# Reordering the tail of the layer-0 FFN: last down projections per token tile, residual, normalisation and hand-over to QKV

A Trainium2 kernel in raw Bass, reviewed for correctness before it was run.

## The reference

~~~python
import math
import jax, jax.numpy as jnp
from jax import lax
import numpy as np
D_MODEL = 1024
BATCH = 1
SEQ = 256
DEPTH = 2
N_MIXERS = 2
N_EVEN = (DEPTH + 1) // 2
N_ODD = DEPTH // 2
N_MOD = 6
POOL_WINDOWS = (2, 4, 8, 16)
N_POOL_GROUPS = len(POOL_WINDOWS)
POOL_GROUP_DIM = D_MODEL // N_POOL_GROUPS
N_HEADS = 8
HEAD_DIM = D_MODEL // (2 * N_HEADS)
V_HEAD_DIM = 2 * HEAD_DIM
LAMBDA_VEC_INIT_STD = 0.1
N_BUCKETS = 32
MAX_DISTANCE = 128
Q_BLOCK = 128
D_FF = ((8 * D_MODEL // 3 + 255) // 256) * 256
N_EXPERTS = 8
TOP_K = 2
D_FF_EXPERT = 7 * D_MODEL // 2
EPS = 1e-6
kernel_name = "hybrid_pool_diffattn_moe_trunk"
def rms_norm(x, g):
    xf = x.astype(jnp.float32)
    y = xf * lax.rsqrt(jnp.mean(xf * xf, axis=-1, keepdims=True) + EPS)
    return (y * g.astype(jnp.float32)).astype(x.dtype)
def pool_mixer(h, w_grp, scale):
    B, S, D = h.shape
    hf = h.reshape(B, S, N_POOL_GROUPS, POOL_GROUP_DIM).astype(jnp.float32)
    cs = jnp.cumsum(hf, axis=1)
    count = jnp.arange(1, S + 1, dtype=jnp.float32)
    outs = []
    for g, w in enumerate(POOL_WINDOWS):
        csg = cs[:, :, g]
        lag = jnp.pad(csg, ((0, 0), (w, 0), (0, 0)))[:, :S]
        mean = (csg - lag) / jnp.minimum(count, float(w))[None, :, None]
        outs.append(mean - hf[:, :, g])
    pooled = jnp.stack(outs, axis=2).astype(h.dtype)
    mixed = jnp.einsum('bsgc,gce->bsge', pooled, w_grp)
    return mixed.reshape(B, S, D) * scale
def rel_bucket(q_pos, k_pos):
    n = jnp.maximum(q_pos[:, None] - k_pos[None, :], 0)
    max_exact = N_BUCKETS // 2
    nf = jnp.maximum(n, 1).astype(jnp.float32)
    large = max_exact + (jnp.log(nf / max_exact) / math.log(MAX_DISTANCE / max_exact)
                         * (N_BUCKETS - max_exact)).astype(jnp.int32)
    large = jnp.minimum(large, N_BUCKETS - 1)
    return jnp.where(n < max_exact, n, large)
def diff_attention(h, w_qkv, w_o, subln_g, lam_vecs, rel_bias, lambda_init):
    B, S, D = h.shape
    q, k, v = jnp.split(h @ w_qkv, 3, axis=-1)
    q = q.reshape(B, S, N_HEADS, 2, HEAD_DIM) * (HEAD_DIM ** -0.5)
    k = k.reshape(B, S, N_HEADS, 2, HEAD_DIM)
    v = v.reshape(B, S, N_HEADS, V_HEAD_DIM)
    lv = lam_vecs.astype(jnp.float32)
    lam = jnp.exp(jnp.sum(lv[0] * lv[1])) - jnp.exp(jnp.sum(lv[2] * lv[3])) + lambda_init
    n_blk = S // Q_BLOCK
    q_blocks = q.reshape(B, n_blk, Q_BLOCK, N_HEADS, 2, HEAD_DIM).transpose(1, 0, 2, 3, 4, 5)
    k_pos = jnp.arange(S)
    def attend(args):
        q_blk, blk = args
        q_pos = blk * Q_BLOCK + jnp.arange(Q_BLOCK)
        bias = rel_bias[rel_bucket(q_pos, k_pos)].astype(jnp.float32).transpose(2, 0, 1)
        s = jnp.einsum('bqhcd,bkhcd->bhcqk', q_blk, k).astype(jnp.float32) + bias[None, :, None]
        s = jnp.where(k_pos[None, :] <= q_pos[:, None], s, -jnp.inf)
        p = jax.nn.softmax(s, axis=-1)
        a = p[:, :, 0] - lam * p[:, :, 1]
        return jnp.einsum('bhqk,bkhe->bqhe', a.astype(v.dtype), v)
    o = lax.map(attend, (q_blocks, jnp.arange(n_blk)))
    o = o.transpose(1, 0, 2, 3, 4).reshape(B, S, N_HEADS, V_HEAD_DIM)
    o = rms_norm(o, subln_g) * (1.0 - lambda_init)
    return o.reshape(B, S, D) @ w_o
def swiglu(t, w_gu, w_down):
    g, u = jnp.split(t @ w_gu, 2, axis=-1)
    return (jax.nn.silu(g) * u) @ w_down
def moe_swiglu(h, w_router, w_gu, w_down):
    B, S, D = h.shape
    t = h.reshape(-1, D)
    logits = (t @ w_router).astype(jnp.float32)
    top_val, top_idx = lax.top_k(logits, TOP_K)
    top_w = jax.nn.softmax(top_val, axis=-1)
    gates = jnp.sum(jax.nn.one_hot(top_idx, N_EXPERTS, dtype=jnp.float32) * top_w[..., None], axis=1)
    out = jnp.zeros_like(t)
    for e in range(N_EXPERTS):
        out = out + gates[:, e:e + 1].astype(t.dtype) * swiglu(t, w_gu[e], w_down[e])
    return out.reshape(B, S, D)
def setup_inputs(seed: int = 0) -> dict:
    key = jax.random.key(seed)
    ks = jax.random.split(key, 17)
    f32 = jnp.float32
    D = D_MODEL
    nrm = lambda k, shape, fan_in: jax.random.normal(k, shape, f32) * (fan_in ** -0.5)
    return {
        "x": jax.random.normal(ks[0], (BATCH, SEQ, D), f32),
        "c": jax.random.normal(ks[1], (BATCH, D), f32),
        "w_mod": nrm(ks[2], (DEPTH, D, N_MOD * D), D) * 0.5,
        "b_mod": 0.01 * jax.random.normal(ks[3], (DEPTH, N_MOD * D), f32),
        "norm_g": 1.0 + 0.05 * jax.random.normal(ks[4], (DEPTH, 4, D), f32),
        "pool_w": nrm(ks[5], (N_EVEN, N_POOL_GROUPS, POOL_GROUP_DIM, POOL_GROUP_DIM), POOL_GROUP_DIM),
        "pool_scale": 1.0 + 0.1 * jax.random.normal(ks[6], (N_EVEN, D), f32),
        "w_qkv": nrm(ks[7], (N_ODD, D, 3 * D), D),
        "w_o": nrm(ks[8], (N_ODD, D, D), D),
        "subln_g": 1.0 + 0.05 * jax.random.normal(ks[9], (N_ODD, V_HEAD_DIM), f32),
        "lambda_vecs": LAMBDA_VEC_INIT_STD * jax.random.normal(ks[10], (N_ODD, 4, HEAD_DIM), f32),
        "rel_bias": 0.5 * jax.random.normal(ks[11], (N_BUCKETS, N_HEADS), f32),
        "ffn_w_gu": nrm(ks[12], (N_EVEN, D, 2 * D_FF), D),
        "ffn_w_down": nrm(ks[13], (N_EVEN, D_FF, D), D_FF),
        "w_router": nrm(ks[14], (N_ODD, D, N_EXPERTS), D),
        "moe_w_gu": nrm(ks[15], (N_ODD, N_EXPERTS, D, 2 * D_FF_EXPERT), D),
        "moe_w_down": nrm(ks[16], (N_ODD, N_EXPERTS, D_FF_EXPERT, D), D_FF_EXPERT),
    }
def reference(x, c, w_mod, b_mod, norm_g, pool_w, pool_scale, w_qkv, w_o, subln_g,
              lambda_vecs, rel_bias, ffn_w_gu, ffn_w_down, w_router, moe_w_gu, moe_w_down):
    mod_all = jnp.einsum('bd,lde->lbe', jax.nn.silu(c), w_mod) + b_mod[:, None]
    for i in range(DEPTH):
        j = i // 2
        shift1, scale1, gate1, shift2, scale2, gate2 = jnp.split(mod_all[i], N_MOD, axis=-1)
        h = rms_norm(x, norm_g[i, 0]) * (1.0 + scale1[:, None]) + shift1[:, None]
        if i % N_MIXERS == 0:
            y = pool_mixer(h, pool_w[j], pool_scale[j])
        else:
            lambda_init = 0.8 - 0.6 * math.exp(-0.3 * i)
            y = diff_attention(h, w_qkv[j], w_o[j], subln_g[j], lambda_vecs[j], rel_bias, lambda_init)
        x = x + gate1[:, None] * rms_norm(y, norm_g[i, 1])
        h = rms_norm(x, norm_g[i, 2]) * (1.0 + scale2[:, None]) + shift2[:, None]
        if i % 2 == 0:
            y = swiglu(h, ffn_w_gu[j], ffn_w_down[j])
        else:
            y = moe_swiglu(h, w_router[j], moe_w_gu[j], moe_w_down[j])
        x = x + gate2[:, None] * rms_norm(y, norm_g[i, 3])
    return x
_drawn_inputs = setup_inputs
def setup_inputs(seed=0):
    import zlib
    import numpy as np
    out = dict(_drawn_inputs(seed))
    spreads = {}
    factors = {}
    for name, (base, spread) in spreads.items():
        noise = np.random.default_rng([zlib.crc32(name.encode()), seed]).standard_normal(out[name].shape)
        drawn = base * np.exp(spread * noise) if base else spread * noise
        out[name] = __import__('jax').numpy.asarray(drawn.astype(out[name].dtype))
    for name, factor in factors.items():
        out[name] = (out[name] * factor).astype(out[name].dtype)
    return out
~~~

## The kernel before

This version passed the check below.

Parts that the change does not touch are left out, as marked.

~~~python
import math
from contextlib import ExitStack
import numpy as np
import concourse.bass as bass
from concourse import mybir
from concourse.alu_op_type import AluOpType as ALU
ACT = mybir.ActivationFunctionType
AX_X = mybir.AxisListType.X
F32 = mybir.dt.float32
F32R = mybir.dt.float32r
BF16 = mybir.dt.bfloat16
I32 = mybir.dt.int32
U32 = mybir.dt.uint32
P = 128
D = 1024
S = 256
T = S // P
KC = D // P
EPS = 1e-6
N_MOD = 6
WINDOWS = (2, 4, 8, 16)
NH = 8
HD = 64
N_BUCKETS = 32
MAX_DISTANCE = 128
FF = 2816
NE = 8
FE = 3584
LAMBDA_INIT = 0.8 - 0.6 * math.exp(-0.3 * 1)
NEG = -3.0e38
RAW = 6
SPL = 3
UNIT = 2048
FC = 256
NCF = FF // FC
FCE = 512
NCE = FE // FCE
MRING = 6
HEAD = [(g, pair) for g in (1, 0, 2, 4) for pair in range(4)]
FFN_MODS = [[], [(1, 0, 0), (1, 0, 1)], [(1, 0, 2), (1, 0, 3)], [(1, 1, 0), (1, 1, 1)], [(1, 1, 2), (1, 1, 3)],
            [(0, 5, 0), (0, 5, 1)], [(0, 5, 2), (0, 5, 3)], [(1, 2, 0), (1, 2, 1)], [(1, 2, 2), (1, 2, 3), (1, 3, 0)],
            [(1, 3, 1), (1, 3, 2), (1, 3, 3)]]
QKV_MODS = [[], [(1, 4, 0), (1, 4, 1)], [(1, 4, 2), (1, 4, 3)], [(1, 5, 0), (1, 5, 1)], [(1, 5, 2), (1, 5, 3)], []]
QKV_ORDER = (4, 0, 1, 2, 3, 5)
R_FFN, Q_FFN = len(HEAD), 0
# ... lines 46 to 51 left out
FFN_STEPS, R_LAST_DOWN, Q_LAST_DOWN, N_QKV_MODS = ffn_steps()
R_QKV, Q_QKV = R_LAST_DOWN + 1, Q_LAST_DOWN + 1
R_GROUP = [R_QKV + 2 * g + sum(len(m) for m in QKV_MODS[:g]) for g in range(6)]
R_WO, Q_WO = R_GROUP[5] + 2, Q_QKV + 12
R_MOE, Q_MOE = R_WO + 4, Q_WO + 4
STEP = 6
EXPERT_UNITS = STEP * NCE
PRE = 4
assert EXPERT_UNITS % RAW == 0 and EXPERT_UNITS % MRING == 0
ROW = [[0, 1, 2, 3, 4, 5], [6, 0, 1, 2, 3, 4]]
ROW_ORDER = [[2, 5], [2, 3, 4, 5]]
ROW_BANK = [[None, None, 0, None, None, 2], [None, None, 0, 6, 0, 6]]
ROW_GAIN = {2: 1, 4: 2, 5: 3}
def gain_loads(i):
    return 16 * (i // 2 if i % 2 else i // 2 - 2)
Y2, X3 = (10, 12), (11, 13)
SCATTER = ((0, 0, 0), (1, 0, 7), (0, 1, 1), (1, 1, 6))
def row_rank(l, g):
    return sum(len(order) for order in ROW_ORDER[:l]) + ROW_ORDER[l].index(g) + 1
def done_rank(l, g):
    return sum((b % 3 == 0) == (g % 3 == 0)
               for a in range(l + 1) for b in ROW_ORDER[a] if row_rank(a, b) <= row_rank(l, g))
def shape_constants():
    consts = np.zeros((P, 5, P), np.float32)
    consts[:, 0] = np.eye(P)
    consts[:, 1] = 1.0
    consts[:, 2] = np.triu(np.ones((P, P)), 1)
    consts[:, 3] = np.arange(P)[None, :]
    consts[:, 4] = np.eye(P)[::-1]
    pool = np.zeros((P, len(WINDOWS), S + P), np.float32)
    for g, w in enumerate(WINDOWS):
# ... lines 83 to 99 left out
def build_trunk(nc, x, c, w_mod, b_mod, norm_g, pool_w, pool_scale, w_qkv, w_o, subln_g, lambda_vecs,
                rel_bias, ffn_w_gu, ffn_w_down, w_router, moe_w_gu, moe_w_down,
                consts_in, pool_in, onehot_in, out):
    bias_dram = nc.dram_tensor("bias_by_distance", (NH, S + P), F32, kind="Internal").ap()
    h_dram = nc.dram_tensor("expert_input", (S, D), F32, kind="Internal").ap()
    acc_dram = [nc.dram_tensor(f"expert_sum{i}", (S + P, D), F32, kind="Internal").ap() for i in range(2)]
    with ExitStack() as ctx:
        def sb(name, shape, dt=F32):
            return ctx.enter_context(nc.sbuf_tensor(name, shape, dt))
        def sem(name):
            return ctx.enter_context(nc.semaphore(name))
        def early(name, shape, dt=F32):
            return before_experts.enter_context(nc.sbuf_tensor(name, shape, dt))
        sb("pad0", [P, 32])
        raw = sb("raw", [P, RAW, UNIT])
        with ExitStack() as at_first:
            at_first.enter_context(nc.sbuf_tensor("shift_pad", [P, 2 * UNIT], F32))
            shift_w = at_first.enter_context(nc.sbuf_tensor("shift_w", [P, 4, UNIT], F32))
# ... lines 118 to 139 left out
        posm = sb("posm", [P, T, NE])
        gates = sb("gates", [P, T, NE + 1])
        numbers = sb("numbers", [P, 4])
        plan = sb("plan", [P, 4])
        slot_gate = sb("slot_gate", [P, 1])
        from_token = sb("from_token", [P, 1], I32)
        to_token = sb("to_token", [P, 1], I32)
        flag = sb("flag", [P, 1], I32)
        cols = sb("cols", [P, 9, KC])
        modc = sb("modc", [P, 5, KC])
        ident, ones, before, slots, reverse = (consts[:, i, :] for i in range(5))
        thi3 = thi[:, :].rearrange("p (k s) -> p k s", k=KC)
        tlo3 = tlo[:, :].rearrange("p (k s) -> p k s", k=KC)
        ghi = thi[:, 0:D].rearrange("p (k s) -> p k s", k=KC)
        glo = tlo[:, 0:D].rearrange("p (k s) -> p k s", k=KC)
        sg = tmp[:, 0:512]
        actf = tmp[:, 512:1024]
        sel = tmp[:, 1024:1280].rearrange("p (t s) -> p t s", t=T)
        selg = tmp[:, 1280:1536].rearrange("p (t s) -> p t s", t=T)
        selg_t = tmp[:, 1536:1792]
        rt = tmp[:, 1792:2304]
        logits = rt[:, 0:16].rearrange("p (t e) -> p t e", t=T)
        top = rt[:, 16:32].rearrange("p (t e) -> p t e", t=T)
        idx_f = rt[:, 48:64].rearrange("p (t e) -> p t e", t=T)
        oh = [rt[:, 64 + 16 * i:80 + 16 * i].rearrange("p (t e) -> p t e", t=T) for i in range(2)]
        mask = rt[:, 96:112].rearrange("p (t e) -> p t e", t=T)
        w2 = rt[:, 112:120]
        cnt = rt[:, 120:124]
        diff = rt[:, 124:126]
        top_idx = sb("top_idx", [P, T, 8], U32)
        sb("pad1", [P, 28])
# ... lines 171 to 212 left out
        ps = ctx.enter_context(nc.psum_tensor("ps", [P, 8, 512], F32))
        def bank(b, n=512):
            return ps[:, b, 0:n]
        VALUE_BANK = (5, 5, 5, 5, 5, 6, 7, 5)
# ... lines 217 to 565 left out
        def _(act):
            def high(r, q, rounds=0, qo=0):
                act.wait_ge(raw_loaded[r % RAW], 32 * (r // RAW + 1) + 32 * rounds)
                if q >= SPL - 1:
                    act.wait_ge(unit_used, max(q - SPL + 1, 1) + qo)
                act.activation(whi[:, q % SPL, :], raw[:, r % RAW, :], ACT.Copy).then_inc(hi_ready, 1)
            def square_x(i):
                for t in range(T):
                    if i == 0:
                        act.wait_ge(x_loaded, 16)
                    else:
                        act.wait_ge(x_done, T * (i - 1) + t + 1)
                    act.activation(ysb[:, t, :], xs[:, t, :], ACT.Square, scale=D ** -0.5,
                                   accum_out=ss[:, 4 * i + t:4 * i + t + 1]).then_inc(ss_ready, 1)
            def normalize(i):
                for t in range(T):
                    act.wait_ge(rstd_ready, 4 * i + t + 1)
                    act.activation(hs[:, t, :], xs[:, t, :], ACT.Copy, scale=rstd[:, 4 * i + t:4 * i + t + 1]).then_inc(h_ready, 1)
            def square_mixed():
                for t in range(T):
                    act.wait_ge(mix_ps, t + 1)
                    act.activation(hs[:, t, :].rearrange("p (h d) -> p h d", h=2), ps[:, 4 + 2 * t:6 + 2 * t, :],
                                   ACT.Square, scale=D ** -0.5, accum_out=ss[:, 2 + t:3 + t]).then_inc(ss_ready, 1)
            def finish_shift(l, g):
                act.wait_ge(row_ps, row_rank(l, g))
                b = ROW_BANK[l][g]
                act.copy(rows[:, ROW[l][g], :].rearrange("p (h d) -> p h d", h=2), ps[:, b:b + 2, :]).then_inc(shift_done, 1)
            act.wait_ge(c_loaded, 16)
            act.activation(silu_c[:, :], silu_c[:, :], ACT.Silu).then_inc(silu_ready, 1)
            act.wait_ge(cols_ps, 1)
            act.copy(cols[:, :, :], ps[:, 6, 0:9 * KC].rearrange("p (i k) -> p i k", k=KC)).then_inc(cols_ready, 1)
            act.wait_ge(dist_ps, 1)
            act.activation(bias_row[:, 0:S], ps[0:NH, 5, 0:S], ACT.Copy, scale=HD ** 0.5).then_inc(dist_ready, 1)
            square_x(0)
            normalize(0)
# ... lines 601 to 604 left out
            for b in range(4):
                act.wait_ge(pooled_ps, b + 1)
                for k in (2 * b, 2 * b + 1):
                    act.activation(pooled_t[:, k, :], ps[:, 4 + b, (k % 2) * S:(k % 2) * S + S], ACT.Copy,
                                   scale=modc[:, 0, k:k + 1]).then_inc(pooled_ready, 1)
            square_mixed()
            square_x(1)
# ... lines 612 to 615 left out
            def modulate(b):
                act.wait_ge(ht_ps, b + 1)
                for k in (2 * b, 2 * b + 1):
                    act.activation(hv[:, k * S:k * S + S], ps[:, 4 + b, (k % 2) * S:(k % 2) * S + S], ACT.Identity,
                                   scale=modc[:, 2, k:k + 1], bias=modc[:, 3, k:k + 1]).then_inc(ht_v, 1)
            def high_modulated(b):
                act.wait_ge(ht_v, 2 * b + 2)
                act.activation(thi[:, 512 * b:512 * b + 512], hv[:, 512 * b:512 * b + 512], ACT.Copy).then_inc(ht_hi, 1)
            act.wait_ge(col_ready, 4)
            for b in range(4):
                modulate(b)
                high_modulated(b)
                if b == 1:
                    high(R_FFN + 1, 1)
            def ffn_act(s):
                act.wait_ge(unit_used, 3 * s + 2)
                b = 2 * (s % 2)
                act.activation(sg.rearrange("p (j s) -> p j s", j=2), ps[:, b:b + 2, 0:FC], ACT.Silu).then_inc(f_sg, 1)
                act.wait_ge(f_act, s + 1)
                act.activation(ahi[:, :], actf, ACT.Copy).then_inc(f_ahi, 1)
            for s, r, q, mods, _ in FFN_STEPS:
                high(r, q)
                high(r + 1, q + 1)
                ffn_act(s)
                high(r + 2 + len(mods), q + 2)
            high(R_QKV - 1, Q_QKV - 1)
            ffn_act(NCF - 1)
            high(R_QKV, Q_QKV)
            high(R_QKV + 1, Q_QKV + 1)
            def modulate_tile(t, b):
                act.wait_ge(ht_ps, 4 + 2 * t + b + 1)
                for k in range(4 * b, 4 * b + 4):
                    act.activation(hv3[:, k, t * P:t * P + P], ps[:, 4 + 2 * t + b, (k % 4) * P:(k % 4) * P + P], ACT.Identity,
                                   scale=modc[:, 0, k:k + 1], bias=modc[:, 1, k:k + 1]).then_inc(ht_v, 1)
                act.wait_ge(ht_v, KC + 8 * t + 4 * b + 4)
                act.activation(thi3[:, 4 * b:4 * b + 4, t * P:t * P + P], hv3[:, 4 * b:4 * b + 4, t * P:t * P + P],
                               ACT.Copy).then_inc(ht_hi, 1)
            for t in range(T):
                if t == 0:
                    act.wait_ge(down_ps, 1)
                else:
                    act.wait_ge(unit_used, Q_QKV)
                act.activation(hs[:, t, :].rearrange("p (h d) -> p h d", h=2), ps[:, 4 + 2 * t:6 + 2 * t, :],
                               ACT.Square, scale=D ** -0.5, accum_out=ss[:, 6 + t:7 + t]).then_inc(ss_ready, 1)
            square_x(2)
            act.wait_ge(col_ready, 6)
            for t in range(T):
                for b in range(2):
                    modulate_tile(t, b)
            act.wait_ge(ss_ready, 4 * 2 + T)
            high(R_GROUP[1], Q_QKV + 2)
            def copy_bias(b):
                act.wait_ge(bias_ps, b + 1)
                act.copy(bias_t[:, 2 * b:2 * b + 2, :], bank(b).rearrange("p (h k) -> p h k", h=2)).then_inc(bias_ready, 1)
            def qkv_out(g):
                act.wait_ge(unit_used, Q_QKV + 2 * g + 2)
                src = ps[:, 4 + 2 * (g % 2):6 + 2 * (g % 2), :]
                c = QKV_ORDER[g]
                if c < 4:
                    dst = qk_t[:, 4 * c:4 * c + 4, :].rearrange("p (b m) s -> p b (m s)", b=2)
# ... lines 676 to 688 left out
            def project_high(u):
                act.wait_ge(raw_loaded[(R_WO + u) % RAW], 32 * ((R_WO + u) // RAW + 1))
                if u:
                    act.wait_ge(unit_used, Q_WO - 3 + u)
                act.activation(o_hi[u], raw[:, (R_WO + u) % RAW, :], ACT.Copy).then_inc(hi_ready, 1)
            project_high(0)
            act.preload_act_table(ACT.Exp)
            qkv_out(4)
            def exps(h):
                act.wait_ge(sc_max, h + 1)
                a, st = att_s[h % 3], stat[:, h % 4]
                for cc in range(2):
                    for t in range(T):
                        k0, k1 = (0, P) if t == 0 else (P, P + S)
                        act.activation(a[:, cc, k0:k1], a[:, cc, k0:k1], ACT.Exp, scale=HD ** -0.5,
                                       bias=st[:, 0, 2 * cc + t:2 * cc + t + 1],
                                       accum_out=st[:, 1, 2 * cc + t:2 * cc + t + 1]).then_inc(sc_exp, 1)
            def at_copy(h):
                act.wait_ge(at_ps, h + 1)
                act.copy(att_at[h % 2], bank(4, 384)).then_inc(at_ready, 1)
            def o_copy(h):
                act.wait_ge(o_ps, h + 1)
                for t in range(T):
                    act.activation(hs[:, t, h * P:h * P + P], ps[:, VALUE_BANK[h], t * P:t * P + P], ACT.Copy,
                                   scale=stat[:, h % 4, 2, t:t + 1]).then_inc(o_ready, 1)
            exps(0)
            exps(1)
# ... lines 716 to 724 left out
            def turned_heads(b):
                act.wait_ge(ot_ps, b + 1)
                act.activation(thi[:, 512 * b:512 * b + 512], turned_bank(b), ACT.Copy, scale=subln[:, 1:2]).then_inc(ot_hi, 1)
            project_high(1)
            at_copy(NH - 1)
# ... lines 730 to 738 left out
            def square_projected(t):
                if t == 0:
                    act.wait_ge(wo_ps, 1)
                else:
                    act.wait_ge(unit_used, Q_MOE)
                act.activation(hs[:, t, :].rearrange("p (h d) -> p h d", h=2), ps[:, 4 + 2 * t:6 + 2 * t, :],
                               ACT.Square, scale=D ** -0.5, accum_out=ss[:, Y2[t]:Y2[t] + 1]).then_inc(ss_ready, 1)
            def square_sum(t):
                act.wait_ge(x_done, T * 2 + t + 1)
                act.activation(ysb[:, t, :], xs[:, t, :], ACT.Square, scale=D ** -0.5,
                               accum_out=ss[:, X3[t]:X3[t] + 1]).then_inc(ss_ready, 1)
# ... lines 750 to 779 left out
            def experts(ps_no):
# ... lines 781 to 792 left out
                def expert(e, first, last):
# ... lines 794 to 820 left out
                    for b in range(2):
                        if last and b:
                            act.wait_ge(unit_used, q0 + EXPERT_UNITS * (e + 1))
                        act.activation(y_e[:, 512 * b:512 * b + 512], bank(4 + b), ACT.Copy,
                                       scale=1.0 if last else slot_gate[:, 0:1]).then_inc(y_ready, 1)
                if ps_no:
                    for m in range(MRING):
# ... lines 828 to 849 left out
            for t in range(T):
                act.wait_ge(scat_done, 3 + t)
                act.activation(hs[:, t, :], moe_out[:, t, :], ACT.Square, scale=D ** -0.5,
                               accum_out=ss[:, 14 + t:15 + t]).then_inc(ss_ready, 1)
            act.wait_ge(out_ready, 3)
            act.dma_start(out[0, P:S, 512:D], xs[:, 1, 512:D]).then_inc(stored_half, 16)
        @block.vector
        def _(dve):
            links = [0]
            def link(ins):
                links[0] += 1
                ins.then_inc(link_s, 1)
                dve.wait_ge(link_s, links[0])
            def low(r, q, rounds=0, qo=0):
                dve.wait_ge(hi_ready, q + 1 + qo)
                dve.tensor_tensor(wlo[:, q % SPL, :], raw[:, r % RAW, :], whi[:, q % SPL, :].bitcast(F32),
                                  ALU.subtract).then_inc(unit_done, 1)
            def low_from(dst, src, hi_part, sem_out):
                dve.tensor_tensor(dst, src, hi_part.bitcast(F32), ALU.subtract).then_inc(sem_out, 1)
            def gemv_unit(r, l, g, cols, n, rounds=0, ro=0, no=0):
                dve.wait_ge(raw_loaded[r % RAW], 32 * (r // RAW + 1) + 32 * rounds)
                row = rows[:, ROW[l][g], :]
                if n > 0:
                    dve.wait_ge(unit_done, r + ro)
                dve.scalar_tensor_tensor(row, raw[:, r % RAW, 0:D], cols(0), row, ALU.mult, ALU.add).then_inc(gemv, 1)
                dve.wait_ge(gemv, n + 1 + no)
                dve.scalar_tensor_tensor(row, raw[:, r % RAW, D:2 * D], cols(1), row, ALU.mult, ALU.add).then_inc(unit_done, 1)
            def gemv_units(r, mods, n):
                for i, (l, g, pair) in enumerate(mods):
                    gemv_unit(r + i, l, g, lambda kk: silu_c[:, 2 * pair + kk:2 * pair + kk + 1], n + i)
            def finish_rows(l, groups):
                for g in groups:
# ... lines 882 to 893 left out
                    else:
                        dve.tensor_tensor(row, src, gv, ALU.mult).then_inc(row_done, 1)
            def inverse_root(i, col):
                cc = 4 * i + col
                dve.wait_ge(rstd_ready, cc + 1)
                return rstd[:, cc:cc + 1]
            def residual_mixer():
                gv = rows[:, ROW[0][2], :].rearrange("p (h d) -> p h d", h=2)
                dve.wait_ge(row_done, done_rank(0, 2))
                for t in range(T):
                    dve.wait_ge(ss_ready, 3 + t)
                    dve.tensor_tensor(rows[:, t, :].rearrange("p (h d) -> p h d", h=2), ps[:, 4 + 2 * t:6 + 2 * t, :], gv,
                                      ALU.mult).then_inc(gated, 1)
                for t in range(T):
                    rs = inverse_root(0, 2 + t)
                    dve.wait_ge(gated, T)
                    dve.scalar_tensor_tensor(xs[:, t, :], rows[:, t, :], rs, xs[:, t, :], ALU.mult, ALU.add).then_inc(x_done, 1)
            def residual_tile(l, g, t, base, y_col):
                gv = rows[:, ROW[l][g], :].rearrange("p (h d) -> p h d", h=2)
                dve.wait_ge(ss_ready, y_col + 1)
                dve.tensor_tensor(ysb[:, t, :].rearrange("p (h d) -> p h d", h=2), ps[:, 4 + 2 * t:6 + 2 * t, :], gv,
                                  ALU.mult).then_inc(gated, 1)
                dve.wait_ge(rstd_ready, y_col + 1)
                dve.wait_ge(gated, base + t + 1)
                dve.scalar_tensor_tensor(xs[:, t, :], ysb[:, t, :], rstd[:, y_col:y_col + 1], xs[:, t, :],
                                         ALU.mult, ALU.add).then_inc(x_done, 1)
            def head_units(units):
                for r in units:
                    g, pair = HEAD[r]
                    row = rows[:, ROW[0][g], :]
                    dve.wait_ge(raw_loaded[r % RAW], 32 * (r // RAW + 1))
                    if pair:
                        dve.wait_ge(unit_done, r)
                        dve.scalar_tensor_tensor(row, raw[:, r % RAW, 0:D], silu_c[:, 2 * pair:2 * pair + 1], row,
                                                 ALU.mult, ALU.add).then_inc(gemv, 1)
                    else:
                        dve.tensor_scalar(row, raw[:, r % RAW, 0:D], silu_c[:, 0:1], None, ALU.mult).then_inc(gemv, 1)
                    dve.wait_ge(gemv, r + 1)
                    dve.scalar_tensor_tensor(row, raw[:, r % RAW, D:2 * D], silu_c[:, 2 * pair + 1:2 * pair + 2], row,
                                             ALU.mult, ALU.add).then_inc(unit_done, 1)
            def scale_columns(i, n, src):
                dve.wait_ge(col_ps, n)
# ... lines 936 to 969 left out
                dve.wait_ge(ht_hi, b + 1)
                low_from(tlo[:, 512 * b:512 * b + 512], hv[:, 512 * b:512 * b + 512], thi[:, 512 * b:512 * b + 512], ht_lo)
            dve.wait_ge(lam_exp, 1)
            dve.wait_ge(subln_loaded, 16)
            link(dve.tensor_tensor(lam[:, 0:1], lam[:, 3:4], lam[:, 2:3], ALU.subtract))
            link(dve.tensor_scalar(lam[:, 0:1], lam[:, 0:1], -LAMBDA_INIT, None, ALU.add))
            link(dve.tensor_scalar(subln[:, 1:2], subln[:, 0:1], 1.0 - LAMBDA_INIT, None, ALU.mult))
            dve.wait_ge(bmod_loaded[1], 16)
            dve.wait_ge(bmod_loaded[2], 32)
            dve.wait_ge(bmod_loaded[3], 16)
            def ffn_act(s):
                dve.wait_ge(f_sg, s + 1)
                b = 2 * (s % 2)
                dve.tensor_tensor(actf.rearrange("p (j s) -> p j s", j=2), sg.rearrange("p (j s) -> p j s", j=2),
                                  ps[:, b:b + 2, FC:2 * FC], ALU.mult).then_inc(f_act, 1)
                dve.wait_ge(f_ahi, s + 1)
                low_from(alo[:, :], actf, ahi[:, :], f_alo)
            for s, r, q, mods, n in FFN_STEPS:
                low(r, q)
                low(r + 1, q + 1)
                gemv_units(r + 2, mods, n)
                ffn_act(s)
                low(r + 2 + len(mods), q + 2)
            low(R_QKV - 1, Q_QKV - 1)
            ffn_act(NCF - 1)
            finish_rows(0, (5,))
            low(R_QKV, Q_QKV)
            dve.wait_ge(row_done, done_rank(0, 5))
            for t in range(T):
                residual_tile(0, 5, t, T, 6 + t)
            dve.wait_ge(col_ps, 6)
            dve.scalar_tensor_tensor(modc[:, 0, :], ps[:, 3, 0:KC], 1.0, cols[:, 8, :], ALU.add, ALU.mult).then_inc(col_ready, 1)
            dve.tensor_copy(modc[:, 1, :], ps[:, 3, KC:2 * KC]).then_inc(col_ready, 1)
            for t in range(T):
                rs = inverse_root(2, t)
                dve.wait_ge(x_done, T + t + 1)
                dve.tensor_scalar(hs[:, t, :], xs[:, t, :], rs, None, ALU.mult).then_inc(h_ready, 1)
            for t in range(T):
                for b in range(2):
                    dve.wait_ge(ht_hi, 4 + 2 * t + b + 1)
                    part = (slice(None), slice(4 * b, 4 * b + 4), slice(t * P, t * P + P))
                    low_from(tlo3[part], hv3[part], thi3[part], ht_lo)
                    if t == 0 and b == 0:
                        low(R_QKV + 1, Q_QKV + 1)
            n = N_QKV_MODS
            for g in range(6):
                if g:
                    low(R_GROUP[g], Q_QKV + 2 * g)
                    low(R_GROUP[g] + 1, Q_QKV + 2 * g + 1)
                gemv_units(R_GROUP[g] + 2, QKV_MODS[g], n)
                n += len(QKV_MODS[g])
            def project_low(u):
                dve.wait_ge(hi_ready, Q_WO + u + 1)
                x, y = raw[:, (R_WO + u) % RAW, :], o_hi[u].bitcast(F32)
                if u:
                    dve.tensor_tensor(o_lo[u], x, y, ALU.subtract).then_inc(unit_done, 1)
                    return
                for out, a, b in ((o_lo[0][:, 0:D], 0, D), (ahi[:, :], D, D + 512), (alo[:, :], D + 512, UNIT)):
                    ins = dve.tensor_tensor(out, x[:, a:b], y[:, a:b], ALU.subtract)
                ins.then_inc(unit_done, 1)
            project_low(0)
            def row_max(h):
# ... lines 1032 to 1043 left out
                link(ins)
                dve.tensor_scalar(st[:, 0, :], st[:, 0, :], -HD ** -0.5, None, ALU.mult).then_inc(sc_max, 1)
            def combine(h):
                a, st = att_s[h % 3], stat[:, h % 4]
# ... lines 1048 to 1062 left out
            def head_eps(pair):
                dve.wait_ge(oms_ready, 2 * T * (pair + 1))
                o4 = oss[:, 2 * pair:2 * pair + 2, :].rearrange("p h t -> p (h t)")
                dve.tensor_scalar(o4, o4, EPS, None, ALU.add).then_inc(omse_ready, 1)
            def head_norm(pair):
                dve.wait_ge(orstd_ready, pair + 1)
# ... lines 1069 to 1089 left out
            def turned_low(b):
                dve.wait_ge(ot_hi, b + 1)
                dve.scalar_tensor_tensor(tlo[:, 512 * b:512 * b + 512], turned_bank(b), subln[:, 1:2],
                                         thi[:, 512 * b:512 * b + 512].bitcast(F32), ALU.mult, ALU.subtract).then_inc(ot_lo, 1)
            head_square(NH - 3)
            head_eps(2)
# ... lines 1096 to 1107 left out
            project_low(3)
            finish_rows(1, (4,))
            dve.wait_ge(more_consts_loaded, 16)
            dve.tensor_copy(counting[:, 0, :], before).then_inc(counting_ready, 1)
            dve.tensor_copy(counting[:, 1, :], ones).then_inc(counting_ready, 1)
            dve.wait_ge(wr_loaded, 32)
            dve.tensor_copy(gates[:, :, NE], numbers[:, 0:T])
            def expert_low(ps_no, m, e=0):
                r, q = R_MOE + ps_no * NE * EXPERT_UNITS + m, Q_MOE + ps_no * NE * EXPERT_UNITS + m
                dve.wait_ge(hi_ready, q + 1 + EXPERT_UNITS * e)
                dve.tensor_tensor(m_lo[m % MRING], raw[:, r % RAW, :], m_hi[m % MRING].bitcast(F32),
                                  ALU.subtract).then_inc(unit_done, 1)
            dve.wait_ge(row_done, done_rank(1, 4))
            dve.wait_ge(shift_done, done_rank(1, 3))
            for t in range(T):
                residual_tile(1, 2, t, 2 * T, Y2[t])
                dve.wait_ge(x_done, 2 * T + t + 1)
                dve.tensor_tensor(hs[:, t, :], xs[:, t, :], rows[:, ROW[1][4], :], ALU.mult).then_inc(scaled, 1)
                dve.wait_ge(rstd_ready, X3[t] + 1)
                dve.wait_ge(scaled, t + 1)
                dve.scalar_tensor_tensor(hs[:, t, :], hs[:, t, :], rstd[:, X3[t]:X3[t] + 1], rows[:, ROW[1][3], :],
                                         ALU.mult, ALU.add).then_inc(h_ready, 1)
            expert_low(0, 0)
            dve.wait_ge(ht_ps, 4 * 2 + 4)
            dve.tensor_copy(ht32[:, 4:8, P:S], bank(3).rearrange("p (k s) -> p k s", k=4)).then_inc(ht32_rest, 1)
            dve.wait_ge(lg_ps, 1)
            link(dve.tensor_copy(logits, bank(4, 16).rearrange("p (t e) -> p t e", t=T)))
            for t in range(T):
                ins = dve.max(top[:, t, :], logits[:, t, :])
            link(ins)
            for t in range(T):
# ... lines 1139 to 1164 left out
            def experts(ps_no):
                q0, j0, n0 = Q_MOE + ps_no * NE * EXPERT_UNITS, ps_no * NE, ps_no * NE * NCE
                b0 = ps_no * (NE - 1)
                def select(e):
                    for t in range(T):
                        dve.tensor_scalar(sel[:, t, :], slots, posm[:, t, bass.ds(e, 1)], None, ALU.is_equal).then_inc(sel_ready, 1)
                def select_gated(e):
                    for t in range(T):
# ... lines 1173 to 1194 left out
                def times_up(c, n, used):
                    dve.wait_ge(e_sg, n + 1)
                    dve.wait_ge(unit_used, used)
                    dve.tensor_tensor(actf, sg, bank(2 * (c % 2) + 1), ALU.mult).then_inc(e_act, 1)
                def act_low(n):
                    dve.wait_ge(e_ahi, n + 1)
                    low_from(alo[:, :], bank(6), ahi[:, :], e_alo)
                def add_scattered():
                    dve.wait_ge(acc_loaded, 16 * (ps_no + 1))
                    if ps_no:
                        dve.tensor_tensor(moe_out, moe_out, hs[:, :, :], ALU.add).then_inc(acc_added, 1)
                        dve.wait_ge(acc_added, 1)
                    for i, (t, half, b) in enumerate(SCATTER):
# ... lines 1208 to 1286 left out
        def _(pe):
# ... lines 1288 to 1334 left out
            for b in range(4):
# ... lines 1336 to 1345 left out
                mm.then_inc(pooled_ps, 1)
            pe.wait_ge(unit_done, 8)
            pe.wait_ge(pooled_ready, KC)
            column_sums(0, 0, ps[:, 7, KC:2 * KC])
# ... lines 1350 to 1368 left out
            shift_unit(0)
            pe.wait_ge(unit_done, 12)
            for h in range(2):
                mm = pe.matmul(bank(ROW_BANK[0][2] + h), ones, rows[:, 2, h * 512:h * 512 + 512], start=False, stop=True)
# ... lines 1373 to 1376 left out
            for t in range(T):
                pe.wait_ge(h_ready, T + t + 1)
                for b in range(4):
                    for k in (2 * b, 2 * b + 1):
# ... lines 1381 to 1389 left out
            keep_clock(2, 16)
            pe.wait_ge(unit_done, 16)
            column_sums(0, 4, ps[:, 1, 0:KC])
            keep_clock(2, 40)
            def ffn_gate_up(s, r, q, first=False):
                for kh in range(2):
                    pe.wait_ge(unit_done, r + kh + 1)
                    sl = (q + kh) % SPL
                    for kk in range(4):
# ... lines 1399 to 1401 left out
                        for jj in range(2):
                            for g in range(2):
                                c0 = kk * 512 + g * FC + jj * P
                                o = ps[:, 2 * (s % 2) + jj, g * S:g * S + S]
                                mm = three(o, whi[:, sl, c0:c0 + P], wlo[:, sl, c0:c0 + P], thi3[:, k, :], tlo3[:, k, :],
                                           k == 0 and g == 0, k == KC - 1 and g == 1, True)
                    mm.then_inc(unit_used, 1)
            def ffn_down(s, r, q):
                pe.wait_ge(f_alo, s + 1)
                pe.wait_ge(unit_done, r + 1)
                sl = q % SPL
                for jj in range(2):
                    for t in range(T):
                        a = slice(jj * S + t * P, jj * S + t * P + P)
                        for half in range(2):
                            w = slice(jj * D + half * 512, jj * D + half * 512 + 512)
                            mm = three(bank(4 + 2 * t + half), ahi[:, a], alo[:, a], whi[:, sl, w], wlo[:, sl, w], False, False, True)
                mm.then_inc(unit_used, 1)
            ffn_gate_up(0, R_FFN, 0, first=True)
            pe.wait_ge(zeros_ready, 1)
            pe.wait_ge(x_done, T)
            for b in range(4, 8):
                zero_bank(b)
            for s, r, q, mods, _ in FFN_STEPS:
                ffn_gate_up(s + 1, r, q)
                ffn_down(s, r + 2 + len(mods), q + 2)
            row_sum(0, 5)
            pe.wait_ge(f_alo, NCF)
            pe.wait_ge(unit_done, R_LAST_DOWN + 1)
            for t in range(T):
                for jj in range(2):
                    a = slice(jj * S + t * P, jj * S + t * P + P)
                    for half in range(2):
                        w = slice(jj * D + half * 512, jj * D + half * 512 + 512)
                        mm = three(bank(4 + 2 * t + half), ahi[:, a], alo[:, a], whi[:, Q_LAST_DOWN % SPL, w],
                                   wlo[:, Q_LAST_DOWN % SPL, w], False, jj == 1, True)
                mm.then_inc(unit_used if t else down_ps, 1)
            pe.wait_ge(row_done, done_rank(0, 5))
            column_sums(1, 1, ps[:, 3, 0:KC])
            column_sums(1, 0, ps[:, 3, KC:2 * KC])
            def bias(b):
                pe.matmul(bank(b), reverse, bias_rev[:, 2 * b:2 * b + 2, :].rearrange("p h k -> p (h k)"),
                          start=True, stop=True).then_inc(bias_ps, 1)
            def turn_normalized(t):
                pe.wait_ge(h_ready, 2 * T + t + 1)
                for b in range(2):
                    for k in range(4 * b, 4 * b + 4):
                        mm = pe.transpose(ps[:, 4 + 2 * t + b, (k % 4) * P:(k % 4) * P + P], hs[:, t, k * P:k * P + P], ident)
                    mm.then_inc(ht_ps, 1)
            pe.wait_ge(bias_loaded, 16)
            pe.wait_ge(more_consts_loaded, 16)
            bias(0)
            bias(1)
            turn_normalized(0)
            turn_normalized(1)
            bias(2)
            def qkv_group(g):
                if g >= 2:
                    pe.wait_ge(qkv_ready, g - 1)
                for kh in range(2):
                    r, q = R_GROUP[g] + kh, Q_QKV + 2 * g + kh
                    pe.wait_ge(unit_done, r + 1)
                    for kk in range(4):
                        k = 4 * kh + kk
                        for m in range(4):
                            c0 = kk * 512 + m * P
                            o = ps[:, 4 + 2 * (g % 2) + m // 2, (m % 2) * S:(m % 2) * S + S]
                            mm = three(o, whi[:, q % SPL, c0:c0 + P], wlo[:, q % SPL, c0:c0 + P],
                                       thi3[:, k, :], tlo3[:, k, :], k == 0 and m % 2 == 0, k == KC - 1 and m % 2 == 1, True)
                    mm.then_inc(unit_used, 1)
            for t in range(T):
                for kh in range(2):
                    pe.wait_ge(ht_lo, 4 + 2 * t + kh + 1)
                    if t == 0:
                        pe.wait_ge(unit_done, R_GROUP[0] + kh + 1)
                    q = Q_QKV + kh
                    for kk in range(4):
# ... lines 1479 to 1481 left out
                    if t:
                        mm.then_inc(unit_used, 1)
            pe.wait_ge(col_ready, 6)
            bias(3)
# ... lines 1486 to 1489 left out
            def last_values(k):
                kh, kk = divmod(k, 4)
                q, w = Q_QKV + 10 + kh, slice(kk * 512, kk * 512 + 512)
                if kk == 0:
                    pe.wait_ge(unit_done, R_GROUP[5] + kh + 1)
                for t in range(T):
                    mm = three(bank(6 + t), thi3[:, k, t * P:t * P + P], tlo3[:, k, t * P:t * P + P],
                               whi[:, q % SPL, w], wlo[:, q % SPL, w], k == 0, k == KC - 1, False)
                if kk == 3:
                    mm.then_inc(unit_used, 1)
            def scores(h):
                if h == 4:
# ... lines 1502 to 1744 left out
def kernel(x, c, w_mod, b_mod, norm_g, pool_w, pool_scale, w_qkv, w_o, subln_g, lambda_vecs, rel_bias,
# ... lines 1746 to 1756 left out
    aps = {name: nc.dram_tensor(name, a.shape, F32, kind="ExternalInput").ap() for name, a in arrays.items()}
    out = nc.dram_tensor("out", (1, S, D), F32, kind="ExternalOutput").ap()
# ... lines 1759 to 1762 left out
~~~

## The change

The change shortens the serial tail between the layer-0 FFN and the QKV projection. The last FFN chunk's activations go to `thi`/`tlo`, which are free after the last gate/up, so they need not wait for the previous down projection. The last two down projections run token tile by token tile, so tile 0 can be squared, added to the residual and normalised while tile 1 is still multiplying. Statistics columns are renumbered to `Y1`/`X2` to match the new order, and any third modulation unit of an FFN step moves behind `ffn_act`.

~~~diff
--- before.py
+++ after.py
@@ -63,8 +63,9 @@
 ROW_BANK = [[None, None, 0, None, None, 2], [None, None, 0, 6, 0, 6]]
 ROW_GAIN = {2: 1, 4: 2, 5: 3}
 def gain_loads(i):
     return 16 * (i // 2 if i % 2 else i // 2 - 2)
+Y1, X2 = (6, 8), (7, 9)
 Y2, X3 = (10, 12), (11, 13)
 SCATTER = ((0, 0, 0), (1, 0, 7), (0, 1, 1), (1, 1, 6))
 def row_rank(l, g):
     return sum(len(order) for order in ROW_ORDER[:l]) + ROW_ORDER[l].index(g) + 1
@@ -151,8 +152,9 @@
         thi3 = thi[:, :].rearrange("p (k s) -> p k s", k=KC)
         tlo3 = tlo[:, :].rearrange("p (k s) -> p k s", k=KC)
         ghi = thi[:, 0:D].rearrange("p (k s) -> p k s", k=KC)
         glo = tlo[:, 0:D].rearrange("p (k s) -> p k s", k=KC)
+        last_hi, last_lo = thi[:, 0:512], tlo[:, 0:512]
         sg = tmp[:, 0:512]
         actf = tmp[:, 512:1024]
         sel = tmp[:, 1024:1280].rearrange("p (t s) -> p t s", t=T)
         selg = tmp[:, 1280:1536].rearrange("p (t s) -> p t s", t=T)
@@ -637,28 +639,39 @@
                 high(r, q)
                 high(r + 1, q + 1)
                 ffn_act(s)
                 high(r + 2 + len(mods), q + 2)
-            high(R_QKV - 1, Q_QKV - 1)
-            ffn_act(NCF - 1)
+            high(R_LAST_DOWN, Q_LAST_DOWN)
+            act.wait_ge(unit_used, 3 * NCF - 2)
+            b = 2 * ((NCF - 1) % 2)
+            act.activation(sg.rearrange("p (j s) -> p j s", j=2), ps[:, b:b + 2, 0:FC], ACT.Silu).then_inc(f_sg, 1)
+            act.wait_ge(f_act, NCF)
+            act.activation(last_hi, actf, ACT.Copy).then_inc(f_ahi, 1)
             high(R_QKV, Q_QKV)
-            high(R_QKV + 1, Q_QKV + 1)
             def modulate_tile(t, b):
                 act.wait_ge(ht_ps, 4 + 2 * t + b + 1)
                 for k in range(4 * b, 4 * b + 4):
                     act.activation(hv3[:, k, t * P:t * P + P], ps[:, 4 + 2 * t + b, (k % 4) * P:(k % 4) * P + P], ACT.Identity,
                                    scale=modc[:, 0, k:k + 1], bias=modc[:, 1, k:k + 1]).then_inc(ht_v, 1)
                 act.wait_ge(ht_v, KC + 8 * t + 4 * b + 4)
                 act.activation(thi3[:, 4 * b:4 * b + 4, t * P:t * P + P], hv3[:, 4 * b:4 * b + 4, t * P:t * P + P],
                                ACT.Copy).then_inc(ht_hi, 1)
-            for t in range(T):
+            def square_down(t):
                 if t == 0:
                     act.wait_ge(down_ps, 1)
                 else:
                     act.wait_ge(unit_used, Q_QKV)
                 act.activation(hs[:, t, :].rearrange("p (h d) -> p h d", h=2), ps[:, 4 + 2 * t:6 + 2 * t, :],
-                               ACT.Square, scale=D ** -0.5, accum_out=ss[:, 6 + t:7 + t]).then_inc(ss_ready, 1)
-            square_x(2)
+                               ACT.Square, scale=D ** -0.5, accum_out=ss[:, Y1[t]:Y1[t] + 1]).then_inc(ss_ready, 1)
+            def square_residual(t):
+                act.wait_ge(x_done, T + t + 1)
+                act.activation(ysb[:, t, :], xs[:, t, :], ACT.Square, scale=D ** -0.5,
+                               accum_out=ss[:, X2[t]:X2[t] + 1]).then_inc(ss_ready, 1)
+            square_down(0)
+            square_residual(0)
+            square_down(1)
+            high(R_QKV + 1, Q_QKV + 1)
+            square_residual(1)
             act.wait_ge(col_ready, 6)
             for t in range(T):
                 for b in range(2):
                     modulate_tile(t, b)
@@ -907,13 +920,14 @@
                 for t in range(T):
                     rs = inverse_root(0, 2 + t)
                     dve.wait_ge(gated, T)
                     dve.scalar_tensor_tensor(xs[:, t, :], rows[:, t, :], rs, xs[:, t, :], ALU.mult, ALU.add).then_inc(x_done, 1)
-            def residual_tile(l, g, t, base, y_col):
+            def gated_tile(l, g, t, y_col):
                 gv = rows[:, ROW[l][g], :].rearrange("p (h d) -> p h d", h=2)
                 dve.wait_ge(ss_ready, y_col + 1)
                 dve.tensor_tensor(ysb[:, t, :].rearrange("p (h d) -> p h d", h=2), ps[:, 4 + 2 * t:6 + 2 * t, :], gv,
                                   ALU.mult).then_inc(gated, 1)
+            def residual_tile(t, base, y_col):
                 dve.wait_ge(rstd_ready, y_col + 1)
                 dve.wait_ge(gated, base + t + 1)
                 dve.scalar_tensor_tensor(xs[:, t, :], ysb[:, t, :], rstd[:, y_col:y_col + 1], xs[:, t, :],
                                          ALU.mult, ALU.add).then_inc(x_done, 1)
@@ -981,30 +995,39 @@
                 dve.wait_ge(f_sg, s + 1)
                 b = 2 * (s % 2)
                 dve.tensor_tensor(actf.rearrange("p (j s) -> p j s", j=2), sg.rearrange("p (j s) -> p j s", j=2),
                                   ps[:, b:b + 2, FC:2 * FC], ALU.mult).then_inc(f_act, 1)
+            def ffn_low(s, lo_part, hi_part):
                 dve.wait_ge(f_ahi, s + 1)
-                low_from(alo[:, :], actf, ahi[:, :], f_alo)
+                low_from(lo_part, actf, hi_part, f_alo)
             for s, r, q, mods, n in FFN_STEPS:
                 low(r, q)
                 low(r + 1, q + 1)
-                gemv_units(r + 2, mods, n)
+                m = min(len(mods), 2)
+                gemv_units(r + 2, mods[:m], n)
                 ffn_act(s)
+                gemv_units(r + 2 + m, mods[m:], n + m)
+                ffn_low(s, alo[:, :], ahi[:, :])
                 low(r + 2 + len(mods), q + 2)
-            low(R_QKV - 1, Q_QKV - 1)
+            low(R_LAST_DOWN, Q_LAST_DOWN)
             ffn_act(NCF - 1)
+            ffn_low(NCF - 1, last_lo, last_hi)
             finish_rows(0, (5,))
             low(R_QKV, Q_QKV)
+            def normalize_tile(t):
+                dve.wait_ge(rstd_ready, X2[t] + 1)
+                dve.wait_ge(x_done, T + t + 1)
+                dve.tensor_scalar(hs[:, t, :], xs[:, t, :], rstd[:, X2[t]:X2[t] + 1], None, ALU.mult).then_inc(h_ready, 1)
             dve.wait_ge(row_done, done_rank(0, 5))
-            for t in range(T):
-                residual_tile(0, 5, t, T, 6 + t)
+            gated_tile(0, 5, 0, Y1[0])
+            residual_tile(0, T, Y1[0])
+            normalize_tile(0)
+            gated_tile(0, 5, 1, Y1[1])
             dve.wait_ge(col_ps, 6)
             dve.scalar_tensor_tensor(modc[:, 0, :], ps[:, 3, 0:KC], 1.0, cols[:, 8, :], ALU.add, ALU.mult).then_inc(col_ready, 1)
             dve.tensor_copy(modc[:, 1, :], ps[:, 3, KC:2 * KC]).then_inc(col_ready, 1)
-            for t in range(T):
-                rs = inverse_root(2, t)
-                dve.wait_ge(x_done, T + t + 1)
-                dve.tensor_scalar(hs[:, t, :], xs[:, t, :], rs, None, ALU.mult).then_inc(h_ready, 1)
+            residual_tile(1, T, Y1[1])
+            normalize_tile(1)
             for t in range(T):
                 for b in range(2):
                     dve.wait_ge(ht_hi, 4 + 2 * t + b + 1)
                     part = (slice(None), slice(4 * b, 4 * b + 4), slice(t * P, t * P + P))
@@ -1119,9 +1142,10 @@
                                   ALU.subtract).then_inc(unit_done, 1)
             dve.wait_ge(row_done, done_rank(1, 4))
             dve.wait_ge(shift_done, done_rank(1, 3))
             for t in range(T):
-                residual_tile(1, 2, t, 2 * T, Y2[t])
+                gated_tile(1, 2, t, Y2[t])
+                residual_tile(t, 2 * T, Y2[t])
                 dve.wait_ge(x_done, 2 * T + t + 1)
                 dve.tensor_tensor(hs[:, t, :], xs[:, t, :], rows[:, ROW[1][4], :], ALU.mult).then_inc(scaled, 1)
                 dve.wait_ge(rstd_ready, X3[t] + 1)
                 dve.wait_ge(scaled, t + 1)
@@ -1421,22 +1445,30 @@
             pe.wait_ge(zeros_ready, 1)
             pe.wait_ge(x_done, T)
             for b in range(4, 8):
                 zero_bank(b)
-            for s, r, q, mods, _ in FFN_STEPS:
+            for s, r, q, mods, _ in FFN_STEPS[:-1]:
                 ffn_gate_up(s + 1, r, q)
                 ffn_down(s, r + 2 + len(mods), q + 2)
+            _, r, q, mods, _ = FFN_STEPS[-1]
+            ffn_gate_up(NCF - 1, r, q)
             row_sum(0, 5)
-            pe.wait_ge(f_alo, NCF)
-            pe.wait_ge(unit_done, R_LAST_DOWN + 1)
-            for t in range(T):
+            def down_tile(t, hi_part, lo_part, sl, last):
                 for jj in range(2):
                     a = slice(jj * S + t * P, jj * S + t * P + P)
                     for half in range(2):
                         w = slice(jj * D + half * 512, jj * D + half * 512 + 512)
-                        mm = three(bank(4 + 2 * t + half), ahi[:, a], alo[:, a], whi[:, Q_LAST_DOWN % SPL, w],
-                                   wlo[:, Q_LAST_DOWN % SPL, w], False, jj == 1, True)
-                mm.then_inc(unit_used if t else down_ps, 1)
+                        mm = three(bank(4 + 2 * t + half), hi_part[:, a], lo_part[:, a], whi[:, sl, w], wlo[:, sl, w],
+                                   False, last and jj == 1, True)
+                return mm
+            pe.wait_ge(f_alo, NCF - 1)
+            pe.wait_ge(unit_done, r + 2 + len(mods) + 1)
+            down_tile(0, ahi, alo, (q + 2) % SPL, False)
+            pe.wait_ge(f_alo, NCF)
+            pe.wait_ge(unit_done, R_LAST_DOWN + 1)
+            down_tile(0, last_hi, last_lo, Q_LAST_DOWN % SPL, True).then_inc(down_ps, 1)
+            down_tile(1, ahi, alo, (q + 2) % SPL, False).then_inc(unit_used, 1)
+            down_tile(1, last_hi, last_lo, Q_LAST_DOWN % SPL, True).then_inc(unit_used, 1)
             pe.wait_ge(row_done, done_rank(0, 5))
             column_sums(1, 1, ps[:, 3, 0:KC])
             column_sums(1, 0, ps[:, 3, KC:2 * KC])
             def bias(b):
@@ -1449,11 +1481,11 @@
                         mm = pe.transpose(ps[:, 4 + 2 * t + b, (k % 4) * P:(k % 4) * P + P], hs[:, t, k * P:k * P + P], ident)
                     mm.then_inc(ht_ps, 1)
             pe.wait_ge(bias_loaded, 16)
             pe.wait_ge(more_consts_loaded, 16)
+            turn_normalized(0)
             bias(0)
             bias(1)
-            turn_normalized(0)
             turn_normalized(1)
             bias(2)
             def qkv_group(g):
                 if g >= 2:
~~~

## The check

The check is the build for the chip, then a run in the instruction-level simulator with its race detector on. The run must end, and the outputs must be finite and agree with the reference within bounds. The ways it can end:

A. it passes
B. a data race: two accesses to the same memory (SBUF, PSUM or DRAM) that nothing orders, a PSUM bank conflict among them
C. a semaphore race: a wait that different increments can meet, or an increment or clear that is not ordered with a wait and can change what the wait sees
D. deadlock or hang: instructions wait on each other for ever, whether the build finds the cycle, the simulator stops, or the run times out
E. NaN or inf turns up in an output or on the way
F. wrong values: finite, but they differ from the reference by more than the check allows
G. a read of memory that was never written or still holds another tile's data, or an access out of bounds
H. the build refuses the kernel: no space, an operand or instruction that the hardware rules do not allow, or a check of the builder such as low-precision accumulation
I. the chip stops the program with an error

## The review, before the run

The riskiest part is PSUM reuse around `row_sum(0, 5)`. The `unit_used` numbering and the new per-tile chain come next.

**Banks 2 and 3.** `ROW_BANK[0][5]` is 2, so `row_sum(0, 5)` writes banks 2 and 3. Chunk 9 of the FFN used the same banks, since `2 * (s % 2)` is 2 for s = 9. They are read by the ACT Silu on `ps[:, b:b + 2, 0:FC]` and the DVE multiply on `ps[:, b:b + 2, FC:2 * FC]`.

In the old order `ffn_down(9)` ran before `row_sum`. Its `pe.wait_ge(f_alo, s + 1)`, with value 10, proved both reads finished. Now PE runs `ffn_gate_up(NCF - 1, r, q)`, then `row_sum(0, 5)`, and only then `pe.wait_ge(f_alo, NCF - 1)`.

The visible waits before `row_sum` do not replace it:
- `ffn_gate_up(10)` waits for `unit_done` r+1 and r+2, which are the two `low` calls.
- DVE issues those before `gemv_units(r + 2, mods[:m], n)` and `ffn_act(9)`.
- The previous `f_alo` wait, in `ffn_down(8)`, has value 9 and covers chunk 8 only.

Timing does not rescue it. After `low(r+1)`, DVE has two gemv units (four 1024-wide operations, each unit behind a raw load) before the multiply. PE has only the second half of gate/up left, 48 matmuls of 256 columns. The write can land in banks still being read. The Trainium skill's "PSUM — Partial Sum Buffer" treats a TensorE write beside another engine's read of one bank and quadrant as a collision.

The body of `row_sum` is not shown. Neighbouring code puts waits at the call site (`pe.wait_ge(row_done, ...)` before `column_sums`). A `unit_done` wait for the row-5 units would not help, because they finished at step 6. This place deserves the least trust.

**`unit_used`.** Nine full steps reach 29 and the last gate/up reaches 31. The two tile-1 calls give 32 and 33 = `Q_QKV`. `high(R_LAST_DOWN, 32)` needs 30, `high(R_QKV, 33)` needs 31 and `high(R_QKV + 1, 34)` needs 32. Each matches the last reader of its `whi` slot. Slot `(q + 2) % SPL` is 31 % 3, correct for down 9.

**`last_hi`/`last_lo`.** ACT writes `thi[:, 0:512]` after `unit_used` 31, when the last gate/up has finished reading `thi`. DVE writes `tlo` after `f_ahi` 11. PE reads both after `f_alo` 11. `modulate_tile` overwrites `last_hi`, and DVE's `low_from` after its `ht_hi` overwrites `last_lo`, only after `ht_ps`, which PE issues behind the down matmuls. `ahi`/`alo` keep chunk 9 until much later. Safe.

**`sg`/`actf`.** Earlier `f_act` and `f_ahi` waits still protect both. Safe.

**Statistics.** ACT produces columns 6, 7, 8, 9 in the order y0, x0, y1, x1. DVE waits for the matching `ss_ready` and `rstd_ready` counts. This needs the hidden root code to work column by column, which existing waits and the `Y2`/`X3` order suggest. `gated` goes 3, 4; `x_done` goes 3, 4; `h_ready` goes 5, 6. All match.

**Deadlock.** `normalize_tile(0)` needs x0's square, which needs `residual_tile(0)`, which needs y0's root. None depends on tile 1. PE reaches `column_sums` before blocking on `h_ready` 5. No cycle found.

**Banks 4 to 7.** `turn_normalized(0)` writes banks 4 and 5 after `h_ready` 5, behind the ACT square and DVE gating. Tile 1 does the same on 6 and 7. Biases 0 and 1 follow `f_alo` 11. Safe.

**Split gemv.** `r + 2 + m` and `n + m` keep `unit_done` and `gemv` consecutive. No raw load needs the delayed unit earlier.

**Numerics and layout.** The partial sums and the `stop` flag on the final jj are unchanged. `last_hi` is sliced 512 wide like `ahi`. Nothing new is read unwritten.

Chances: A 14%, B 74%, C 2%, D 4%, E 1%, F 3%, G 1%, H 1%, I 0%.

Forecast: B.

## The result

The version failed with a data race.

~~~text
PsumBankConflict: PSUM bank conflict (core 0): PE WRITE(ps) and the earlier DVE READ(ps) both use PSUM bank 2, partitions 0-31, and nothing orders them: the earlier instruction is DVE instruction #150 and engine PE is only synchronized with DVE instructions through #145. Two engines may not access one 2048-byte PSUM bank within the same 32-partition quadrant at the same time, reads included and whether or not their bytes overlap (here partitions 0-127 on DVE and 0-127 on PE): the bank is one single-ported RAM per partition and the hardware does not arbitrate. On trn2 the NEFF runs to completion and NRT reports TRAINIUM_NC_ERROR_TYPE_PSUM_COLLISION (NRT_EXEC_COMPLETED_WITH_ERR, code 1004), a colliding read can return corrupted data and a colliding Activation or DVE write is mostly dropped; measured for every pairing of a PE write, an Activation read or write and a DVE read or write in one block, clean across quadrants and across banks. Order the two with a semaphore wait, or put them on different banks. (neuron-cc's scheduler fences such pairs, in a pass concourse does not run; Tile serializes the accesses to each PSUM bank.)
Prior Instruction I-4098 : DVE TensorTensor wait:S[f_sg]>=10 out=[dt.float32@tmp_set+512:[[2304, 128], [1, 512]]] in=[dt.float32@tmp_set:[[2304, 128], [1, 512]], dt.float32@ps_set+1280:[[4096, 128], [512, 2], [1, 256]]] op=AluOpType.mult  update:S[f_act]++1
Current Instruction I-7224 :  PE Matmult out=[dt.float32@ps_set+1024:[[4096, 128], [1, 512]]] in=[dt.float32@rows_set+5120:[[7168, 128], [1, 512]], dt.float32@consts_set+128:[[640, 128], [1, 128]]] start_tensor_calc=True stop_tensor_calc=True tile_size=(128, 128) tile_position=(0, 0) 
~~~

## The repair

A later version passed the same check. Against the failing version:

~~~diff
--- before.py
+++ after.py
@@ -1003,18 +1003,19 @@
                 low(r, q)
                 low(r + 1, q + 1)
                 m = min(len(mods), 2)
                 gemv_units(r + 2, mods[:m], n)
                 ffn_act(s)
                 gemv_units(r + 2 + m, mods[m:], n + m)
                 ffn_low(s, alo[:, :], ahi[:, :])
                 low(r + 2 + len(mods), q + 2)
             low(R_LAST_DOWN, Q_LAST_DOWN)
+            dve.wait_ge(f_alo, NCF - 1)
             ffn_act(NCF - 1)
             ffn_low(NCF - 1, last_lo, last_hi)
             finish_rows(0, (5,))
             low(R_QKV, Q_QKV)
             def normalize_tile(t):
                 dve.wait_ge(rstd_ready, X2[t] + 1)
                 dve.wait_ge(x_done, T + t + 1)
                 dve.tensor_scalar(hs[:, t, :], xs[:, t, :], rstd[:, X2[t]:X2[t] + 1], None, ALU.mult).then_inc(h_ready, 1)
             dve.wait_ge(row_done, done_rank(0, 5))
@@ -1445,28 +1446,28 @@
             pe.wait_ge(zeros_ready, 1)
             pe.wait_ge(x_done, T)
             for b in range(4, 8):
                 zero_bank(b)
             for s, r, q, mods, _ in FFN_STEPS[:-1]:
                 ffn_gate_up(s + 1, r, q)
                 ffn_down(s, r + 2 + len(mods), q + 2)
             _, r, q, mods, _ = FFN_STEPS[-1]
             ffn_gate_up(NCF - 1, r, q)
+            pe.wait_ge(f_alo, NCF - 1)
             row_sum(0, 5)
             def down_tile(t, hi_part, lo_part, sl, last):
                 for jj in range(2):
                     a = slice(jj * S + t * P, jj * S + t * P + P)
                     for half in range(2):
                         w = slice(jj * D + half * 512, jj * D + half * 512 + 512)
                         mm = three(bank(4 + 2 * t + half), hi_part[:, a], lo_part[:, a], whi[:, sl, w], wlo[:, sl, w],
                                    False, last and jj == 1, True)
                 return mm
-            pe.wait_ge(f_alo, NCF - 1)
             pe.wait_ge(unit_done, r + 2 + len(mods) + 1)
             down_tile(0, ahi, alo, (q + 2) % SPL, False)
             pe.wait_ge(f_alo, NCF)
             pe.wait_ge(unit_done, R_LAST_DOWN + 1)
             down_tile(0, last_hi, last_lo, Q_LAST_DOWN % SPL, True).then_inc(down_ps, 1)
             down_tile(1, ahi, alo, (q + 2) % SPL, False).then_inc(unit_used, 1)
             down_tile(1, last_hi, last_lo, Q_LAST_DOWN % SPL, True).then_inc(unit_used, 1)
             pe.wait_ge(row_done, done_rank(0, 5))
             column_sums(1, 1, ps[:, 3, 0:KC])
~~~

## Which parts matter

Each of these was run through the same check:

- only the part of the repair at lines 1012 to 1012 (from `ffn_act(NCF - 1)`) of the failing version: failed with a data race, as before
- only the part of the repair at lines 1454 to 1454 (from `row_sum(0, 5)`) of the failing version: failed with a data race ("RaceCondition: Single-core race (core 0) / WRITE(tmp) without proper synchronization with prior op READ(tmp) which is DVE instruction #153, but this WRITE is only synchronized with DVE instructions through #151. / Prior Instruction I-4105 : DVE TensorTensor wait:S[f_ahi]>=10 out=[dt.float32r@alo_set:[[512, 128], [1, 512]]] in=[dt.float32@tmp_set+512:[[2304, 128], [1, 512]], dt.float32@ahi_set:[[512, 128], [1, 512]]] op=AluOpType.subtract  update:S[f_alo]++1")
- only the part of the repair at lines 1463 to 1463 (from `pe.wait_ge(f_alo, NCF - 1)`) of the failing version: failed with a data race, as before
- the repair without its part at lines 1012 to 1012 (from `ffn_act(NCF - 1)`) of the failing version: failed with a data race ("RaceCondition: Single-core race (core 0) / WRITE(tmp) without proper synchronization with prior op READ(tmp) which is DVE instruction #153, but this WRITE is only synchronized with DVE instructions through #151. / Prior Instruction I-4105 : DVE TensorTensor wait:S[f_ahi]>=10 out=[dt.float32r@alo_set:[[512, 128], [1, 512]]] in=[dt.float32@tmp_set+512:[[2304, 128], [1, 512]], dt.float32@ahi_set:[[512, 128], [1, 512]]] op=AluOpType.subtract  update:S[f_alo]++1")
- the repair without its part at lines 1454 to 1454 (from `row_sum(0, 5)`) of the failing version: failed with a data race, as before
- the repair without its part at lines 1463 to 1463 (from `pe.wait_ge(f_alo, NCF - 1)`) of the failing version: passed the check

## Why

**The fault.** In the passing version `row_sum(0, 5)` stood after a loop whose last trip ran `ffn_down(9)`. That function opens with `pe.wait_ge(f_alo, s + 1)`, here 10. The change pulls the last trip apart and puts `row_sum(0, 5)` between `ffn_gate_up(NCF - 1, r, q)` and `pe.wait_ge(f_alo, NCF - 1)`.

**The message.** The PE output starts at `ps_set+1024`, which is bank 2, column 0. Its moving operand is `rows_set+5120`, row 5, so it is the first half of `row_sum(0, 5)`. The earlier read starts at `ps_set+1280`, bank 2, column 256, and waits for `f_sg` >= 10. It is therefore the multiply of `ffn_act(9)`, the up half of chunk 9.

The instruction numbers fit the code if waits are not counted. The last wait of PE on DVE that is shown before it is in `ffn_gate_up(10)`, for the second `low`, #145. Two gemv units of two instructions each are #146 to #149, and the multiply is #150. The hidden body of `row_sum` thus adds no wait that covers it.

By the code, the ACT Silu of chunk 9 reads the same banks and also comes after everything PE has waited for. The tool names only the DVE read.

**A second fault, hidden behind the first.** The same wait also protected `actf`. In the passing version ACT's Silu for chunk 10 waited for `unit_used` 32, which `ffn_down(9)` posts after seeing `f_alo` 10. DVE's `f_sg` 11 therefore implied that the chunk 9 subtraction had finished reading `actf`. The change lowers that wait to `3 * NCF - 2` = 31, which only the last gate/up posts.

The chunk 10 multiply then writes `actf` without being ordered behind that read. After #150, step 9's third gemv unit is #151 and #152, and the subtraction into `alo` is #153. The wait on `gemv` inside that unit covers #151, which matches "synchronized with DVE instructions through #151". That message does not print the current instruction. The code and the place of the repair point to the chunk 10 multiply.

**The repair.** Two lines do the work, and both add a real order rather than only silencing the check:
- `pe.wait_ge(f_alo, NCF - 1)` before `row_sum(0, 5)`. The tenth `f_alo` is posted by #153, which comes after #150 and, through `f_sg`, after the ACT Silu. Alone it removes the bank conflict, and the `tmp` race then appears. Without it the run fails as before.
- `dve.wait_ge(f_alo, NCF - 1)` before `ffn_act(NCF - 1)`. It makes DVE wait for its own subtraction before overwriting `actf`. Alone it changes nothing in the result, because PE still does not wait. Without it the `tmp` race remains.

Deleting the later `pe.wait_ge(f_alo, NCF - 1)` has nothing to do with the cure. That edit alone fails as before, and the repair without it passes. The wait is merely redundant once the earlier one stands.

**Not settled.** The checker reasons from semaphores, so the message does not show that the two bank 2 accesses overlapped in time. Moving `row_sum(0, 5)` back behind the existing wait, together with the DVE wait, should serve as well.

## On a chip

The bank conflict can do harm: the tool message and the Trainium skill's "PSUM — Partial Sum Buffer" say that the hardware does not arbitrate, that the run ends with error 1004, and that a colliding read can return wrong data. For the `actf` race nothing shown establishes harm: by the code it is a DVE write after a DVE read with two `low` instructions between them, and the skill's "VectorE: DVE Perf Modes" reports stale data between two such instructions for reads after writes without a semaphore, not for a write after a read.

## The review in hindsight

The review named the right letter, place and cause. The deciding step was to ask what `pe.wait_ge(f_alo, s + 1)`, with value 10, had proved in the old order, and then to check that the remaining waits stop at the two `low` calls. The message's #145 and #150 match that count.

It has one real flaw. It closed `actf` with "Earlier `f_act` and `f_ahi` waits still protect both. Safe." That holds for `sg`, and for ACT's read of `actf`. It does not hold for DVE's own subtraction, whose completion is signalled by `f_alo`.

The review checked that `unit_used` 31 freed `thi`, but did not ask what the old value 32 had carried besides. In the old code 32 was posted by `ffn_down(9)` behind `f_alo` 10, so lowering the ACT wait to 31 cut the chain to DVE's `f_sg` 11. The runs of parts show that a repair of the PE side alone still fails.

## What to carry to other kernels

When a change moves a wait, or lowers the count that a wait asks for, list everything the old wait implied, on other engines too. Here one `f_alo` wait ordered both the reuse of a PSUM bank and, through `unit_used` and `f_sg`, the reuse of an SBUF buffer. Check a buffer against the completion of each of its readers separately, including a reader on the engine that writes it next. After closing the first reported race, look for a second one behind the same removed edge.
